# A change to a kernel

A Trainium2 kernel in raw Bass. Each change is traced through the code before it is run; then its result is given, and at the end why.

## The inputs

From the reference program:

~~~python
D_MODEL = 1024
BATCH = 1
SEQ = 512
DEPTH = 1
N_HEADS = 16
HEAD_DIM = 64
N_KV_GROUPS = 4
HEADS_PER_GROUP = N_HEADS // N_KV_GROUPS
CMP_BLOCK = 32
CMP_STRIDE = 16
CMP_HIDDEN = 256
SEL_BLOCK = 64
N_SELECT = 16
WINDOW = 512
NSA_Q_BLOCK = 64
FORCE = 1e4
CONV_DIM = D_MODEL
CONV_WIDTH = 3
N_MEM = 256
MEM_HEADS = 4
MEM_HEAD_DIM = D_MODEL // MEM_HEADS
REL_BUCKETS = 32
REL_MAX_DIST = 128
D_FF = 2816
EPS = 1e-6
NEG = -1e30
NSA_WIDTH = N_HEADS * HEAD_DIM
KV_WIDTH = N_KV_GROUPS * HEAD_DIM
MEM_WIDTH = MEM_HEADS * MEM_HEAD_DIM
IN_SPLITS = (NSA_WIDTH, 6 * KV_WIDTH, 3 * N_HEADS, 3 * CONV_DIM, MEM_WIDTH, 3 * D_MODEL)
IN_WIDTH = NSA_WIDTH + 6 * KV_WIDTH + 3 * N_HEADS + 3 * CONV_DIM + MEM_WIDTH + 3 * D_MODEL
DEPTH_2 = 2
HEAD_DIM_2 = D_MODEL // N_HEADS
HD = N_HEADS * HEAD_DIM_2
D_FF_2 = ((8 * D_MODEL + 3 * 256 - 1) // (3 * 256)) * 256
PLE_DIM = 256
BLOCK_Q = 128
N_A = DEPTH_2 // 2
N_B = DEPTH_2 - N_A
_drawn_inputs = setup_inputs
def setup_inputs(seed=0):
    out = dict(first_inputs(seed))
    for name, value in second_inputs(seed + 1).items():
        if name != "x":
            out[name + "_2"] = value
    return out
def setup_inputs(seed=0):
    import zlib
    import numpy as np
    out = dict(_drawn_inputs(seed))
    spreads = {}
    factors = {'q_norm_g': 8.0,
     'k_norm_g': 8.0,
     'cmp_pe_k': 8.0,
     'cmp_pe_v': 4.69,
     'conv_b': 5.753,
     'mem_norm_g': 8.0,
     'mem_q_norm_g': 8.0,
     'mem_k_norm_g': 8.0,
     'ffn2_norm_g': 3.076,
     'attn_norm_g_2': 3.402,
     'shared_norm_g_2': 4.027,
     'shared_b_f_2': 5.988,
     'shared_k_norm_g_2': 8.0,
     'fox_q_norm_g_2': 8.0,
     'ple_norm_g_2': 46.756,
     'ffn_norm_g_2': 4.469}
    for name, (base, spread) in spreads.items():
        noise = np.random.default_rng([zlib.crc32(name.encode()), seed]).standard_normal(out[name].shape)
        drawn = base * np.exp(spread * noise) if base else spread * noise
        out[name] = __import__('jax').numpy.asarray(drawn.astype(out[name].dtype))
    for name, factor in factors.items():
        out[name] = (out[name] * factor).astype(out[name].dtype)
    return out
~~~

## The kernel

This version passes the check below. Parts that the changes do not touch are left out, as marked.

~~~python
from contextlib import ExitStack
import concourse.bass as bass
import numpy as np
from concourse import mybir
F32 = mybir.dt.float32
F32R = mybir.dt.float32r
ACT = mybir.ActivationFunctionType
ALU = mybir.AluOpType
AX = mybir.AxisListType
P = 128
D = 1024
S = 512
NCH = D // P
# ... lines 14 to 18 left out
NMEM = 256
# ... lines 20 to 29 left out
STREAM = [
    ("ffn0_in", 44, K8), ("ffn0_out", 16, K11),
    ("qkv0", 20, K8), ("qmem", 8, K8), ("memkv", 16, K8), ("gnsa", 8, K8), ("conv", 32, K8),
# ... lines 33 to 55 left out
SPLITS = [("ffn0_norm", 8), ("ffn0", NF), ("mix_norm", 8), ("mem_norm", 8), ("gmem", 8),
# ... lines 57 to 60 left out
MEANS = ["ffn0", "mix", "mem", "ffn1", "attn0", "ffn2", "ple0", "shared", "ffn3", "ple1"]
VEC = {}
_at = 0
for _name, _n in [("ffn0", 8), ("mix", 8), ("ffn1", 8), ("attn0", 8), ("attn1", 8), ("shared", 8),
                  ("ffn2", 8), ("ffn3", 8), ("ple0", 8), ("ple1", 8), ("mem", 8), ("convw", 24), ("convb", 8),
# ... lines 66 to 72 left out
for _name, _n in [("ident", 128), ("mean_d", 128), ("mean_head", 128), ("mean_mem", 128),
                  ("neg_tri", 128), ("neg_ones", 128), ("below", 128), ("cum", 512), ("causal", 512)]:
    CON[_name] = _at
    _at += _n
NCON = _at
def build(nc, w8, w11, x_t, mem_t, p_t, vec_d, con_d, wg_d, wf_d, cw1_d, cw2_d, rel_d, hot_d, aug_d, out_t, stop=99):
    es = ExitStack()
    with es:
# ... lines 81 to 83 left out
        def sem(name):
            if name not in sems:
                sems[name] = es.enter_context(nc.semaphore(name))
            return sems[name]
        x = sb("x", [P, NCH, S])
        a_hi = sb("a_hi", [P, NCH, S], F32R)
        a_lo = sb("a_lo", [P, NCH, S], F32R)
# ... lines 91 to 99 left out
        con = sb("con", [P, NCON])
# ... lines 101 to 104 left out
        mask_r = sb("mask_r", [P, P], F32R)
        ident_r = sb("ident_r", [P, P], F32R)
        def cst(name, n=P, p=P):
            return con[0:p, CON[name]:CON[name] + n]
        def vcol(name, k=0, n=1):
            return vec[:, VEC[name] + k:VEC[name] + k + n]
        ident = cst("ident")
# ... lines 112 to 118 left out
        with ExitStack() as ph:
            q_t = sb("q_t", [P, NCH, S], F32, ph)
            with ExitStack() as ph2:
                cw1 = [sb(f"cw1{i}", [P, 8, 256], F32, ph2) for i in range(2)]
            mixed = sb("mixed", [P, NCH, S], F32, ph)
            with ExitStack() as ph2:
# ... lines 125 to 129 left out
                with ExitStack() as ph3:
# ... lines 131 to 135 left out
                    wg_raw = sb("wg_raw", [P, NCH * 48], F32, ph3)
                    wg_hi = sb("wg_hi", [P, NCH * 48], F32R, ph3)
                    wg_lo = sb("wg_lo", [P, NCH * 48], F32R, ph3)
# ... lines 139 to 145 left out
            with ExitStack() as ph2:
                with ExitStack() as ph3:
                    memx = sb("memx", [P, NCH, NMEM], F32, ph3)
                    m_hi = sb("m_hi", [P, NCH, NMEM], F32R, ph3)
                    m_lo = sb("m_lo", [P, NCH, NMEM], F32R, ph3)
                with ExitStack() as ph3:
                    om = sb("om", [P, NCH, S], F32, ph3)
# ... lines 153 to 155 left out
                sb("phase_pad", [P, 3 * NCH * NMEM], F32, ph2)
                with ExitStack() as ph3:
                    km = sb("km", [P, NCH, NMEM], F32, ph3)
                    vm = sb("vm", [P, 2, D], F32, ph3)
                    mprob = [sb(f"mprob{i}", [P, NMEM], F32, ph3) for i in range(2)]
                    mprob_t = sb("mprob_t", [P, 2, S], F32, ph3)
                with ExitStack() as ph3:
                    b_hi = sb("b_hi", [P, NCH, S], F32R, ph3)
                    b_lo = sb("b_lo", [P, NCH, S], F32R, ph3)
        with ExitStack() as ph:
            q2 = sb("q2", [P, NCH, S], F32, ph)
            k2 = sb("k2", [P, NCH, S], F32, ph)
# ... lines 168 to 174 left out
            with ExitStack() as ph2:
# ... lines 176 to 180 left out
                with ExitStack() as ph3:
                    wf_raw = sb("wf_raw", [P, NCH * NH], F32, ph3)
                    wf_hi = sb("wf_hi", [P, NCH * NH], F32R, ph3)
                    wf_lo = sb("wf_lo", [P, NCH * NH], F32R, ph3)
                    fl = sb("fl", [P, 3, NTT * NH], F32, ph3)
                    fcum = sb("fcum", [NH, S], F32, ph3)
        with ExitStack() as ph:
# ... lines 188 to 190 left out
            proj = sb("proj", [P, NCH, S], F32, ph)
        table_d = nc.dram_tensor("bias_table", [NH, 1024], F32)
        rows_d = nc.dram_tensor("bias_rows", [NH, P * 1024], F32)
        fcum_d = nc.dram_tensor("forget_cumsum", [NH, S], F32)
# ... lines 195 to 202 left out
        def groups(eng, name, per, body, ahead=0, first=0):
# ... lines 204 to 215 left out
        def steady(eng, body, run=None):
# ... lines 217 to 229 left out
            def wait(self, n):
                self.eng.wait_ge(self.sem, self.off + n)
# ... lines 232 to 241 left out
        split_base = {}
        q = 0
        for nm, n in SPLITS:
            split_base[nm] = q
            q += n
        tiles = {
# ... lines 248 to 253 left out
            "qmem": [("norm", q_t[:, c, :], negmq[:, c % 2:c % 2 + 1], "mean_mem", 2) for c in range(8)],
# ... lines 255 to 269 left out
        taken0, n = {}, 4
        for nm, units, nk in STREAM:
            taken0[nm] = n
# ... lines 273 to 280 left out
        z_ops = [(0, 0, 512), (1, 512, 512), (2, 1024, 256)]
        z_at = [0, 512, 1024, 896]
        p_at = [0, 128, 384, 768]
        @block.sync
        def _(eng):
            def load(u, i, k, per=4):
                v, nk = u + k, BLOCKS[u + k]
                if not (isinstance(i, int) and v + 4 * i < 4):
                    eng.wait_ge(sem("w_lo_ready"), 4 * i + v - 3)
# ... lines 290 to 295 stand in the diff
                while u + n < last_unit and BLOCKS[u + n] == BLOCKS[u]:
                    n += 1
                head = 4 if u == 0 else 0
                for k in range(head):
                    load(u, 0, k)
                its = (n - head) // 4
                def body(i, u=u + head):
                    for k in range(4):
                        load(u, i, k)
# ... lines 305 to 312 left out
        def _(eng):
            mm = eng.matmul
            def unit(u, off, dst, hi, lo, nk, start=True, stop=True, kbase=0, w0=0, parts=None):
                s = u % 2
                eng.wait_ge(sem("w_lo_ready"), u + off + 1)
                for b in range(nk):
                    w = slice((w0 + b) * P, (w0 + b + 1) * P)
                    if parts is not None:
                        eng.wait_ge(sem("lo_done"), 2 + parts + b + 1)
                    mm(dst, w_hi[s][:, w], hi[:, kbase + b], start=start and b == 0, stop=False)
                    mm(dst, w_lo[s][:, w], hi[:, kbase + b], start=False, stop=False)
                    last = mm(dst, w_hi[s][:, w], lo[:, kbase + b], start=False, stop=stop and b == nk - 1)
                return last
            def mean(name, n=S, b=4):
                eng.wait_ge(sem("sqsum_done"), mean_no[name] + 1)
                mm(bank[b][:, 0:n], cst("mean_d"), sqsum[:, 0:n], start=True, stop=True)\
                    .then_inc(sem("mean_done"), 1)
            def ffn(f, name):
                mean(f"ffn{f}")
                u, q = U0[f"ffn{f}_in"], split_base[f"ffn{f}"]
                def body(i):
                    for k in range(4):
                        if not isinstance(i, int) or i:
                            eng.wait_ge(sem("tmp_ready"), q + 2 * i + k // 2 - 1)
                        unit(u + k, 4 * i, bank[k][:, :], a_hi, a_lo, K8,
                             parts=split_base[f"ffn{f}_norm"] if k == 0 else None).then_inc(sem("unit_done"), 1)
# ... lines 339 to 350 left out
            def project(name, hi, lo, n=S, parts=None, midway=None):
                u, ts = U0[name], tiles[name]
                g, vn = norm0[name], v0[name]
                pending, ended = [], []
                def post():
                    nonlocal g, vn
                    while pending:
                        kind, t, sq = pending.pop(0)
                        if kind == "norm":
                            size = ts[t][4]
                            eng.wait_ge(sem("tile_taken"), taken0[name] + (ended[-2] + 1 if len(ended) >= 2 else 0))
                            ended.append(t)
                            eng.wait_ge(sem("square_ready"), sq + 1)
                            for j in range(size):
                                last = mm(bank[4 + g % 2][:, 0:n], cst(ts[t][3]), act_t[(sq + 1 - size + j) % 2][:, 0:n],
                                          start=j == 0, stop=j == size - 1)
                            last.then_inc(sem("head_mean"), 1)
                            g += 1
                        else:
                            eng.wait_ge(sem("tile_taken"), taken0[name] + t + 1)
                            if vn >= 2:
                                eng.wait_ge(sem("vtok_done"), vn - 1)
                            for j in range(n // P):
                                last = eng.transpose(bank[6 + vn % 2][:, j * P:(j + 1) * P],
                                                     vt[vn % 2][:, j * P:(j + 1) * P], ident)
                            last.then_inc(sem("v_turned"), 1)
                            vn += 1
                sq = sq0[name]
                for t, tile in enumerate(ts):
                    if t == 4 and midway:
                        midway()
                    eng.wait_ge(sem("tile_taken"), taken0[name] + t - 3)
                    last = unit(u + t, 0, bank[t % 4][:, 0:n], hi, lo, K8, parts=parts if t == 0 else None)
                    last.then_inc(sem("unit_done"), 1)
                    post()
                    if tile[0] == "norm":
                        sq += 1
                        if (sq - sq0[name]) % tile[4] == 0:
                            pending.append(("norm", t, sq - 1))
                    elif tile[0] == "v":
                        pending.append(("v", t, 0))
                post()
            def small(vtotal, w_hi_s, w_lo_s, n, ready, done):
                eng.wait_ge(sem(ready), 1)
                eng.wait_ge(sem("vtok_done"), vtotal)
                for tt in range(NTT):
                    t = slice(tt * P, (tt + 1) * P)
                    for b in range(NCH):
# ... lines 399 to 401 left out
                        last = mm(bank[7][:, tt * n:(tt + 1) * n], a_lo[:, b, t], w_hi_s[:, w],
                                  start=False, stop=b == NCH - 1)
                last.then_inc(sem(done), 1)
            def compress():
                eng.wait_ge(sem("root_done"), norm0["qmem"])
                eng.wait_ge(sem("gates_ready"), 1)
                for kv in range(2):
                    eng.wait_ge(sem("xc_ready"), kv + 1)
                    for half in range(2):
                        eng.wait_ge(sem(f"cw1_in{half}"), 16 * kv + 16)
                        for ht in range(2):
                            if half == 0 and kv == 1:
                                eng.wait_ge(sem("chid_ready"), 2)
                            for j in range(8):
                                last = mm(bank[4 + ht][:, 0:4 * NCMP], cw1[half][:, j, ht * P:(ht + 1) * P],
                                          xc[:, 8 * half + j], start=half == 0 and j == 0,
                                          stop=half == 1 and j == 7)
                        last.then_inc(sem("cw1_used"), 1)
                    eng.wait_ge(sem("chid_ready"), 2 * kv + 2)
                    if kv == 0:
# ... lines 422 to 428 left out
                        mm(bank[7][:, 0:2 * NCMP], cst("mean_head"), csq[:, 0, :], start=True, stop=True)\
# ... lines 430 to 452 left out
            def turn(pb, i4, n, pre):
                for i in range(4):
                    eng.wait_ge(sem(pre + "scaled"), i4 + 4 * n + i + 1)
                    eng.wait_ge(sem(pre + "copied"), i4 + 4 * n + i + 1)
                    for j in range(i + 1):
                        last = eng.transpose(bank[4 + i % 2][:, j * P:(j + 1) * P],
                                             pb[:, p_at[i] + j * P:p_at[i] + (j + 1) * P], ident)
# ... lines 460 to 466 left out
            def nsa():
# ... lines 468 to 481 left out
                def cmp_turn(c, par):
                    eng.wait_ge(sem("n_cscaled"), 2 * c + par + 1)
                    eng.wait_ge(sem("n_cadded"), 2 * c + 3)
                    for i in range(4):
                        last = eng.transpose(bank[6][0:NCMP, i * P:(i + 1) * P], cprob[:, par, i, :], ident)
# ... lines 487 to 521 left out
            def mem_attention():
                eng.wait_ge(sem("tile_taken"), taken0["memkv"] + 8)
# ... lines 524 to 526 left out
                eng.wait_ge(sem("tile_taken"), taken0["gnsa"])
# ... lines 528 to 534 left out
            def mem_scores(t):
# ... lines 536 to 538 left out
                for kc in range(2):
                    last = mm(bank[4 + t % 2][:, 0:NMEM], q_t[:, 2 * mh + kc, i * P:(i + 1) * P],
                              km[:, 2 * mh + kc, :], start=kc == 0, stop=kc == 1)
                last.then_inc(sem("m_scored"), 1)
            def mem_turn(t):
# ... lines 544 to 546 left out
                for kt in range(2):
                    last = eng.transpose(bank[6 + t % 2][:, kt * P:(kt + 1) * P], mprob[t % 2][:, kt * P:(kt + 1) * P], ident)
# ... lines 549 to 559 left out
            def tiles_by_four(name, hi, lo, count, base, parts=None):
                u = U0[name]
                def body(i):
                    for k in range(4):
                        eng.wait_ge(sem(count), base + 4 * i + k - 3)
                        unit(u + k, 4 * i, bank[k][:, :], hi, lo, K8, parts=parts if k == 0 else None).then_inc(sem("unit_done"), 1)
                groups(eng, name, 4, body)
            def stick_breaking():
# ... lines 568 to 574 left out
                def scores(i, e):
# ... lines 576 to 580 left out
                    for j in range(4):
                        mm(z(p, j), ks2[b][r, j * P:(j + 1) * P], qs2[b][r, j * P:S], start=j < 3, stop=False,
                           skip_group_check=True)
                        last = mm(z(p, j)[:, 0:P], mask_r[:, :], ident_r[:, :], start=False, stop=False,
                                  skip_group_check=True)
                    last.then_inc(sem("s_z"), 1)
                def sums(i, e):
                    p = e % 2
                    eng.wait_ge(sem("s_soft"), 4 * i + e + 1)
                    for j in range(4):
                        for jj in range(j, 4):
                            last = mm(z(p, j)[:, (jj - j) * P:S - j * P], cst("neg_tri" if jj == j else "neg_ones"),
# ... lines 593 to 604 left out
                eng.wait_ge(sem("tile_taken"), taken0["sb_qkv"] + 24)
# ... lines 606 to 621 left out
            def forget_cumsum():
                eng.wait_ge(sem("log_f"), 1)
                for tt in range(NTT):
                    last = mm(bank[7][0:NH, tt * P:S], fl[:, 1, tt * NH:(tt + 1) * NH], cst("cum", S - tt * P),
                              start=tt == 0, stop=tt == NTT - 1, skip_group_check=True)
                last.then_inc(sem("fcum_raw"), 1)
            def forgetting():
# ... lines 629 to 636 left out
                eng.wait_ge(sem("tile_taken"), taken0["fox_q"] + 8)
# ... lines 638 to 653 left out
            def ple(n):
                name = f"ple{n}"
                mean(name)
                u = U0[name + "_proj"]
                eng.wait_ge(sem("p_split"), n + 1)
                for t in range(8):
                    eng.wait_ge(sem("tile_taken"), taken0[name + "_proj"] + t - 3)
                    last = unit(u + t // 4, 0, bank[t % 4][:, :], p_hi, p_lo, 2, w0=2 * (t % 4))
                    if t % 4 == 3:
                        last.then_inc(sem("unit_done"), 1)
                eng.wait_ge(sem("tile_taken"), taken0[name + "_proj"] + 8)
                tiles_by_four(name + "_gate", a_hi, a_lo, "x_done", x0[name + "_gate"], split_base[name + "_norm"])
            bias_table()
            eng.wait_ge(sem("const_in"), 16)
# ... lines 668 to 673 stand in the diff
            compress()
            if stop < 2:
                return
            nsa()
            if stop < 3:
                return
            eng.wait_ge(sem("n_out_taken"), 9)
            project("qmem", a_hi, a_lo, midway=lambda: mean("mem", NMEM, 7))
            project("memkv", m_hi, m_lo, NMEM, parts=split_base["mem_norm"])
            mem_attention()
            eng.wait_ge(sem("m_out_taken"), 8)
            tiles_by_four("gnsa", a_hi, a_lo, "tile_taken", taken0["gnsa"])
            tiles_by_four("conv", a_hi, a_lo, "tile_taken", taken0["conv"])
            tiles_by_four("gmem", a_hi, a_lo, "tile_taken", taken0["gmem"])
            tiles_by_four("wo0", b_hi, b_lo, "x_done", x0["wo0"], split_base["gmem"])
# ... lines 689 to 691 left out
            mean("attn0")
            project("sb_qkv", a_hi, a_lo, parts=split_base["attn0_norm"])
# ... lines 694 to 702 left out
            mean("shared")
            project("fox_kv", a_hi, a_lo, parts=split_base["shared_norm"])
            small(v0["fox_q"], wf_hi, wf_lo, NH, "wf_split", "f_raw")
            forget_cumsum()
            project("fox_q", a_hi, a_lo, parts=split_base["attn1_norm"])
# ... lines 708 to 715 left out
        def _(eng):
# ... lines 717 to 721 left out
            def split(v, i, per):
# ... lines 723 to 726 left out
                act(w_hi[v % 2][:, 0:nk * P], raw[v % 4][:, 0:nk * P], ACT.Copy).then_inc(sem("w_hi_ready"), 1)
            def ahead(name, i, k, per):
                v = U0[name] + k + 2
                if isinstance(i, int):
                    v += i * per
                    if v < last_unit:
                        split(v, 0, per)
                else:
                    split(v, i, per)
            def root(name, n=S, b=4):
                log_exp_tables()
# ... lines 738 to 746 stand in the diff
                if mean:
                    root(name, n)
                high_parts(f"{name}_norm", hi, n)
            def ffn(f):
                norm(f"ffn{f}", a_hi)
                u, q = U0[f"ffn{f}_in"], split_base[f"ffn{f}"]
                def body(i):
                    for k in range(4):
# ... lines 755 to 757 left out
                            eng.wait_ge(sem("tmp_ready"), q + 2 * i + k // 2 - 1)
                            act(act_t[k // 2][:, :], bank[k][:, :], ACT.Silu).then_inc(sem("silu_done"), 1)
                        else:
                            h = 2 * i + k // 2
                            eng.wait_ge(sem("tmp_ready"), q + h + 1)
                            act(col(h_hi, h), tmp[k // 2][:, :], ACT.Copy).then_inc(sem("hi_done"), 1)
# ... lines 764 to 768 left out
            def project(name, n=S, midway=None):
                u, ts, g, vn, sq = U0[name], tiles[name], norm0[name], v0[name], sq0[name]
                pending, ended = [], []
                def post():
                    nonlocal g, vn
                    while pending:
                        kind, t = pending.pop(0)
                        if kind == "norm":
                            eng.wait_ge(sem("head_mean"), g + 1)
                            eng.wait_ge(sem("tile_taken"), taken0[name] + (ended[-2] + 1 if len(ended) >= 2 else 0))
                            ended.append(t)
                            own(act(tmp[g % 2][:, 0:n], bank[4 + g % 2][:, 0:n], ACT.Ln, bias=epsc[:, 0:1]))
                            act(tmp[g % 2][:, 0:n], tmp[g % 2][:, 0:n], ACT.Exp, scale=-0.5).then_inc(sem("root_done"), 1)
                            g += 1
                        else:
                            eng.wait_ge(sem("v_turned"), vn + 1)
                            dst, c = ts[t][1], ts[t][2]
                            act(dst[:, 0:n // P, c * P:(c + 1) * P],
                                bank[6 + vn % 2][:, 0:n].rearrange("p (t n) -> p t n", n=P), ACT.Copy)\
                                .then_inc(sem("vtok_done"), 1)
# ... lines 789 to 796 stand in the diff
                            eng.wait_ge(sem("head_mean"), need)
                        eng.wait_ge(sem("unit_done"), u + t + 1)
                        act(act_t[sq % 2][:, 0:n], bank[t % 4][:, 0:n], ACT.Square).then_inc(sem("square_ready"), 1)
                        sq += 1
                    post()
                    if tile[0] == "norm" and (sq - sq0[name]) % tile[4] == 0:
                        pending.append(("norm", t))
                    elif tile[0] == "v":
                        pending.append(("v", t))
                post()
# ... lines 807 to 813 left out
            def copies(pt, heads, n, pre):
                for i in range(4):
                    eng.wait_ge(sem(pre + "turned"), 4 * heads + 4 * n + i + 1)
                    eng.wait_ge(sem(pre + "valued"), heads + n + 1)
                    act(pt[:, 0:i + 1, i * P:(i + 1) * P],
                        bank[4 + i % 2][:, 0:(i + 1) * P].rearrange("p (j n) -> p j n", n=P), ACT.Copy)\
                        .then_inc(sem(pre + "copied"), 1)
            def nsa():
# ... lines 822 to 824 left out
                def ccopy(c, par):
                    eng.wait_ge(sem("n_cturned"), 2 * c + par + 1)
                    eng.wait_ge(sem("n_cvalued"), 2 * c + par + 1)
                    act(cprob_t[0:NCMP, :], bank[6][0:NCMP, :], ACT.Copy).then_inc(sem("n_ccopied"), 1)
# ... lines 829 to 843 left out
            def mem_attention():
                def exp(t):
# ... lines 846 to 848 left out
                    act(mprob[t % 2][:, :], bank[4 + t % 2][:, 0:NMEM], ACT.Exp, scale=-1.0, bias=stat[:, t:t + 1],
                        accum_out=stat[:, 16 + t:17 + t]).then_inc(sem("m_exped"), 1)
                def copy(t):
# ... lines 852 to 855 left out
                    act(mprob_t[:, :, i * P:(i + 1) * P], bank[6 + t % 2][:, 0:NMEM].rearrange("p (k n) -> p k n", n=P),
                        ACT.Copy).then_inc(sem("m_copied"), 1)
# ... lines 858 to 863 left out
            def gate_tiles(name, count, base, high=None):
                u = U0[name]
                def high_part(i, k):
                    eng.wait_ge(sem("tmp_ready"), base + 4 * i + k + 1)
                    act(col(high, 4 * i + k), tmp[k % 2][:, :], ACT.Copy).then_inc(sem("hi_done"), 1)
# ... lines 869 to 879 left out
            def conv():
                u = U0["conv"]
                def body(i):
                    for k in range(4):
                        ahead("conv", i, k, 4)
                        if k == 0:
                            eng.wait_ge(sem("unit_done"), u + 4 * i + 1)
                            eng.wait_ge(sem("tile_taken"), taken0["conv"] + 4 * i)
                            act(cb[:, :], bank[0][:, :], ACT.Copy).then_inc(sem("gates_copied"), 1)
                        if k == 1:
                            eng.wait_ge(sem("unit_done"), u + 4 * i + 2)
                            act(act_t[0][:, :], bank[1][:, :], ACT.Copy).then_inc(sem("gates_copied"), 1)
# ... lines 892 to 895 left out
            def stick_breaking():
# ... lines 897 to 912 left out
                def out(c):
                    eng.wait_ge(sem("s_valued"), 2 * c + 3)
                    act(col(a_hi, c), bank[6][:, :], ACT.Copy).then_inc(sem("s_out_hi"), 1)
# ... lines 916 to 929 left out
            def forgetting():
                exps(fprob[0], 0, 0, "f_", 0)
                exps(fprob[1], 0, 1, "f_", 1)
                def body(i, end):
                    for e in range(4):
# ... lines 935 to 939 left out
                        if e % 2:
                            c = 2 * i + e // 2
                            eng.wait_ge(sem("f_valued"), 2 * c + 3)
                            act(col(a_hi, c), bank[7][:, :], ACT.Copy).then_inc(sem("f_out_hi"), 1)
                loop(eng, 0, 3, lambda i: body(i, False))
                body(3, True)
            def ple(n):
                name = f"ple{n}"
                eng.wait_ge(sem("p_in"), 16 * n + 16)
                act(p_hi[:, :, :], p_raw[:, :, :], ACT.Copy).then_inc(sem("p_hi_done"), 1)
                norm(name, a_hi)
# ... lines 951 to 967 stand in the diff
            project("qkv0")
            eng.wait_ge(sem("wg_in"), 16)
            act(wg_hi[:, :], wg_raw[:, :], ACT.Copy).then_inc(sem("wg_hi_done"), 1)
            eng.wait_ge(sem("gates_raw"), 1)
            act(gates[:, :, :], bank[7][:, 0:NTT * 48].rearrange("p (t n) -> p t n", n=48), ACT.Sigmoid)\
                .then_inc(sem("gates_ready"), 1)
            for kv in range(2):
                if kv == 0:
# ... lines 976 to 983 left out
                    eng.wait_ge(sem("kcmp_mean"), 1)
                    own(act(csq[:, 1, :], bank[7][:, 0:2 * NCMP], ACT.Ln, bias=epsc[:, 0:1]))
                    act(csq[:, 1, :], csq[:, 1, :], ACT.Exp, scale=-0.5).then_inc(sem("kcmp_root"), 1)
                else:
                    eng.wait_ge(sem("vcmp_raw"), 1)
                    act(vcmp[0:NCMP, :], bank[6][0:NCMP, 0:256], ACT.Copy).then_inc(sem("vcmp_done"), 1)
            if stop < 2:
                return
# ... lines 992 to 1001 stand in the diff
            gate_tiles("gnsa", "tile_taken", taken0["gnsa"])
            conv()
            eng.wait_ge(sem("tile_taken"), taken0["gmem"])
            gate_tiles("gmem", "tmp_ready", split_base["gmem"], b_hi)
            groups(eng, "wo0", 4, lambda i: [ahead("wo0", i, k, 4) for k in range(4)], 2)
            ffn(1)
            if stop < 4:
                return
            norm("attn0", a_hi)
            project("sb_qkv")
# ... lines 1012 to 1020 left out
            project("fox_kv")
            eng.wait_ge(sem("wf_in"), 16)
            act(wf_hi[:, :], wf_raw[:, :], ACT.Copy).then_inc(sem("wf_hi_done"), 1)
# ... lines 1024 to 1027 left out
            norm("attn1", a_hi, mean=False)
            project("fox_q")
# ... lines 1030 to 1036 left out
        def _(eng):
            own = Link(eng, "vector_step")
            def wait(name, n):
                eng.wait_ge(sem(name), n)
            def square(c, first=False):
                if first:
                    own(eng.tensor_tensor(sqsum[:, :], x[:, c, :], x[:, c, :], ALU.mult))
                else:
                    own(eng.tensor_tensor(sqtmp[:, :], col(x, c), col(x, c), ALU.mult))
                    own(eng.tensor_tensor(sqsum[:, :], sqsum[:, :], sqtmp[:, :], ALU.add))
            def refine(y, v, t):
# ... lines 1048 to 1054 stand in the diff
                    refine(rstd[:, 0:n], bank[b][:, 0:n], sqtmp[:, 0:n])
                if used:
                    wait("unit_done", used)
                def rest(k):
# ... lines 1059 to 1072 stand in the diff
                own(eng.memset(sqsum[:, :], 0.0))
                def body(i):
                    for k in range(4):
                        wait("unit_done", u + 4 * two * i + two * (k + 1))
                        eng.scalar_tensor_tensor(out=col(x, 4 * i + k), in0=bank[k][:, :], scalar=factor,
                                                 in1=col(x, 4 * i + k), op0=ALU.mult, op1=ALU.add)\
                            .then_inc(sem("x_done"), 1)
                        wait("x_done", xb + 4 * i + k + 1)
                        square(4 * i + k)
                own.loop(0, 2, 8, body)
                eng.sem_inc(sem("sqsum_done"), 1)
            def ffn(f, used):
                normalize(f"ffn{f}", x, f"ffn{f}", a_hi, a_lo, S, used)
                u, q = U0[f"ffn{f}_in"], split_base[f"ffn{f}"]
                def body(i):
                    for j in range(2):
# ... lines 1089 to 1091 left out
                        wait("lo_done", q + h + 1)
                        eng.tensor_tensor(tmp[j][:, :], act_t[j][:, :], bank[2 * j + 1][:, :], ALU.mult)\
                            .then_inc(sem("tmp_ready"), 1)
                        wait("hi_done", q + h + 1)
                        eng.tensor_tensor(col(h_lo, h), tmp[j][:, :], col(h_hi, h).bitcast(F32), ALU.subtract)\
                            .then_inc(sem("lo_done"), 1)
                loop(eng, 0, NF // 2, body)
                update(f"ffn{f}_out", 0.5 if f < 2 else 1.0)
            def project(name, n=S, midway=None):
                u, ts, g, vn = U0[name], tiles[name], norm0[name], v0[name]
                group = []
                scratch = sqtmp if name in ("fox_kv", "qmem") else rstd
# ... lines 1104 to 1111 stand in the diff
                        if len(group) < tile[4]:
                            continue
                        g += 1
                        wait("root_done", g)
                        refine(tmp[(g - 1) % 2][:, 0:n], bank[4 + (g - 1) % 2][:, 0:n], scratch[:, 0:n])
                        for m in group:
                            taken(eng.scalar_tensor_tensor(out=ts[m][1], in0=bank[m % 4][:, 0:n], scalar=ts[m][2],
                                                           in1=tmp[(g - 1) % 2][:, 0:n], op0=ALU.mult, op1=ALU.mult))
                        group = []
                        continue
                    wait("unit_done", u + t + 1)
                    if tile[0] == "plain":
                        taken(eng.tensor_scalar(tile[1], b[:, :], tile[2], None, ALU.mult))
                    elif tile[0] == "v":
                        if vn >= 2:
                            wait("v_turned", vn - 1)
                        taken(eng.tensor_copy(vt[vn % 2][:, 0:n], b[:, 0:n]))
                        vn += 1
                    else:
                        _, dst, kv, pair = tile
                        for par in range(2):
                            r = slice(64 * par, 64 * par + 64)
                            eng.tensor_copy(dst[0:64, kv, 2 * pair + par, :], b[r, :])
                            last = eng.tensor_copy(dst[64:P, kv, 2 * pair + par, 0:S - 1], b[r, 1:S])
                        taken(last)
                        wait("tile_taken", taken0[name] + t + 1)
            def small_rest(lo, full, hi, ready, done):
                wait(ready, 1)
                eng.tensor_tensor(lo[:, :], full[:, :], hi[:, :].bitcast(F32), ALU.subtract).then_inc(sem(done), 1)
# ... lines 1141 to 1213 left out
            def mem_attention():
                def low(t):
                    wait("m_scored", t + 1)
                    eng.tensor_reduce(stat[:, t:t + 1], bank[4 + t % 2][:, 0:NMEM], AX.X, ALU.min)\
# ... lines 1218 to 1236 left out
            def gnsa():
                tk = taken0["gnsa"]
                def body(i):
                    for k in range(4):
                        wait("sigmoid_done", gates0["gnsa"] + 4 * i + k + 1)
                        eng.tensor_tensor(col(mixed, 4 * i + k), col(mixed, 4 * i + k), act_t[k % 2][:, :], ALU.mult)\
                            .then_inc(sem("tile_taken"), 1)
                loop(eng, 0, 2, body)
                wait("tile_taken", tk + 8)
            def conv():
                u, tk = U0["conv"], taken0["conv"]
                own(eng.memset(cu[:, 0:2], 0.0))
                def body(i):
# ... lines 1250 to 1253 left out
                    eng.tensor_tensor(cu[:, 2:S + 2], act_t[0][:, :], bank[2][:, :], ALU.mult).then_inc(sem("tile_taken"), 3)
                    wait("tile_taken", tk + 4 * i + 3)
# ... lines 1256 to 1262 left out
                    eng.tensor_tensor(cy[:, :], cy[:, :], act_t[1][:, :], ALU.mult).then_inc(sem("tile_taken"), 1)
                    wait("tile_taken", tk + 4 * i + 4)
                    own(eng.tensor_tensor(col(mixed, i), col(mixed, i), cy[:, :], ALU.add))
                own.loop(0, 8, 5, body)
            def gmem():
                q, tk = split_base["gmem"], taken0["gmem"]
                def body(i):
                    for k in range(4):
                        c = 4 * i + k
                        wait("sigmoid_done", gates0["gmem"] + c + 1)
                        eng.tensor_tensor(act_t[k % 2][:, :], act_t[k % 2][:, :], col(om, c), ALU.mult)\
                            .then_inc(sem("tile_taken"), 1)
                        wait("tile_taken", tk + c + 1)
                        wait("lo_done", q + c + 1)
                        eng.tensor_tensor(tmp[k % 2][:, :], col(mixed, c), act_t[k % 2][:, :], ALU.add)\
                            .then_inc(sem("tmp_ready"), 1)
                        wait("hi_done", q + c + 1)
                        eng.tensor_tensor(col(b_lo, c), tmp[k % 2][:, :], col(b_hi, c).bitcast(F32), ALU.subtract)\
                            .then_inc(sem("lo_done"), 1)
# ... lines 1282 to 1310 left out
            def forgetting():
                def item(i, e):
                    bias(fprob[e % 2], cst("causal", S), 16 * i, e, "f_", e % 2)
# ... lines 1314 to 1329 left out
            def ple(n, used):
# ... lines 1331 to 1334 left out
                normalize(name, x, name, a_hi, a_lo, S, used)
                u, xb = U0[name + "_proj"], x0[name + "_gate"]
                for t in range(8):
                    wait("unit_done", u + t // 4 + 1)
                    eng.tensor_copy(proj[:, t, :], bank[t % 4][:, :]).then_inc(sem("tile_taken"), 1)
                wait("tile_taken", taken0[name + "_proj"] + 8)
# ... lines 1341 to 1351 left out
            for name, n in (("x_done", 4), ("tile_taken", 4), ("lo_done", 2), ("n_biased", 4), ("f_biased", 4),
                            ("n_copied", 2), ("f_copied", 2), ("n_cadded", 1), ("n_out_taken", 1), ("s_exped", 2),
                            ("s_out_taken", 1), ("f_out_taken", 1)):
                eng.sem_inc(sem(name), n)
            eng.memset(epsc[:, :], EPS).then_inc(sem("eps_set"), 1)
            wait("table_raw", 1)
            for h in range(2):
                eng.tensor_copy(table[:, h * 512:(h + 1) * 512], bank[6 + h][0:NH, :]).then_inc(sem("table_ready"), 1)
            wait("vec_in", 16)
# ... lines 1361 to 1373 stand in the diff
            for kv in range(2):
                if kv:
                    wait("cw1_used", 2)
                last = None
                for j in range(16):
                    last = eng.tensor_scalar(xc[:, j], cc[:, kv, :, 2 * j:2 * j + 16 * NCMP - 15:16],
                                             vcol("pek" if kv == 0 else "pev", j), None, ALU.add)
                last.then_inc(sem("xc_ready"), 1)
                if kv == 0:
# ... lines 1383 to 1386 left out
                                             op0=ALU.mult, op1=ALU.mult).then_inc(sem("kcmp_done"), 1)
            if stop < 2:
                return
            nsa()
            if stop < 3:
                return
            wait("mem_in", 16)
            own(eng.memset(sqsum[:, :], 0.0))
            for c in range(NCH):
# ... lines 1396 to 1402 stand in the diff
            conv()
            gmem()
            update("wo0", 1.0)
            ffn(1, U0["wo0"])
            if stop < 4:
                return
            normalize("attn0", x, "attn0", a_hi, a_lo, S, U0["sb_qkv"])
            project("sb_qkv")
# ... lines 1411 to 1418 left out
            normalize("shared", x, "shared", a_hi, a_lo, S, U0["fox_kv"])
            project("fox_kv")
# ... lines 1421 to 1426 left out
            normalize("attn1", x, "attn1", a_hi, a_lo, S, U0["fox_q"], mean=False)
            wait("fcum_raw", 1)
            eng.tensor_copy(fcum[:, :], bank[7][0:NH, :]).then_inc(sem("fcum_ready"), 1)
            project("fox_q")
# ... lines 1431 to 1437 left out
        def _(eng):
            def rest(v, i):
                nk = BLOCKS[v]
                eng.wait_ge(sem("w_hi_ready"), v + 4 * i + 1)
                eng.tensor_tensor(w_lo[v % 2][:, 0:nk * P], raw[v % 4][:, 0:nk * P],
                                  w_hi[v % 2][:, 0:nk * P].bitcast(F32), ALU.subtract).then_inc(sem("w_lo_ready"), 1)
            def rests(a, b):
                b = min(b, last_unit)
                while a < b:
# ... lines 1447 to 1449 left out
                    def body(i, a=a):
                        for k in range(4):
                            rest(a + k, i)
                    loop(eng, 0, n // 4, body)
                    for v in range(a + n // 4 * 4, a + n):
                        rest(v, 0)
# ... lines 1456 to 1462 left out
            for h in range(0, NH, 4):
                src = bass.AP(tensor=table_d, offset=h * 1024, ap=[[1024, 4], [0, P], [1, 1024]])
                dst = rows_d[h:h + 4, :].rearrange("h (p n) -> h p n", n=1024)
                eng.dma_start(dst, src).then_inc(sem("rows_stored"), 16)
# ... lines 1467 to 1472 left out
            for half in range(2):
                eng.dma_start(cw1[half][:, :, :], cw1_d[half]).then_inc(sem(f"cw1_in{half}"), 16)
            rests(U0["qkv0"] + 2, U0["qmem"] + 2)
            for half in range(2):
                eng.wait_ge(sem("cw1_used"), half + 1)
                eng.dma_start(cw1[half][:, :, :], cw1_d[2 + half]).then_inc(sem(f"cw1_in{half}"), 16)
# ... lines 1479 to 1485 left out
            def head_strip(par, h):
                src = rows_d[bass.ds(h, 1), 127:127 + P * 1023].rearrange("a (p n) -> p (a n)", n=1023)
                eng.dma_start(strip[:, par, :], src[:, 0:STRIP]).then_inc(sem(f"n_strips{par}"), 16)
# ... lines 1489 to 1504 left out
            eng.dma_start(memx[:, :, :], mem_t).then_inc(sem("mem_in"), 16)
            rests(U0["qmem"] + 2, U0["sb_qkv"] + 14)
# ... lines 1507 to 1526 left out
            eng.wait_ge(sem("tile_taken"), taken0["sb_qkv"] + 10)
# ... lines 1528 to 1534 left out
            eng.wait_ge(sem("tile_taken"), taken0["sb_qkv"] + 24)
# ... lines 1536 to 1552 left out
            def forget_rows(c, b):
                src = fcum_d[bass.ds(2 * c, 2), :].rearrange("(a h) n -> a h n", a=1)
                eng.dma_start(augq[b][0:1, :, :], src).then_inc(sem(f"f_aug{b}"), 16)
                eng.dma_start(augk[b][1:2, :, :], src).then_inc(sem(f"f_aug{b}"), 16)
# ... lines 1557 to 1566 left out
            eng.wait_ge(sem("tile_taken"), taken0["fox_q"] + 1)
            qk(0, 0)
            rests(U0["fox_q"] + 6, U0["fox_o"] + 2)
            eng.wait_ge(sem("tile_taken"), taken0["fox_q"] + 8)
# ... lines 1571 to 1579 left out
def constants():
    con = np.zeros((P, NCON), np.float32)
    r, c = np.arange(P)[:, None], np.arange(P)[None, :]
    def put(name, v):
        con[:, CON[name]:CON[name] + v.shape[1]] = v
    put("ident", np.eye(P))
# ... lines 1586 to 1590 left out
    put("below", -BIG * (c >= r))
# ... lines 1592 to 1603 left out
    return con, hot, aug
def kernel(**inputs):
# ... lines 1606 to 1614 left out
    def ffn_out(w):
        b = blocks(w).reshape(NCH, P, 2, K11 * P)
        return b.transpose(0, 2, 1, 3).reshape(2 * NCH, P, K11 * P)
# ... lines 1618 to 1653 left out
    con, hot, aug = constants()
    def w1(w):
        return w.reshape(2, 8, P, 256).transpose(0, 2, 1, 3)
    arrays = {
        "w8": w8, "w11": w11,
        "x_t": a["x"][0].T.reshape(NCH, P, S).transpose(1, 0, 2),
        "mem_t": a["mem"][0].T.reshape(NCH, P, NMEM).transpose(1, 0, 2),
        "p_t": a["p_2"][:, 0].transpose(0, 2, 1).reshape(2, 2, P, S).transpose(0, 2, 1, 3),
        "vec": vec, "con": con,
        "wg": wg.reshape(NCH, P, 48).transpose(1, 0, 2).reshape(P, NCH * 48),
        "wf": kvf[:, 2 * D:].reshape(NCH, P, NH).transpose(1, 0, 2).reshape(P, NCH * NH),
# ... lines 1665 to 1672 left out
    out = nc.dram_tensor("out_t", (P, NCH, S), F32, kind="ExternalOutput").ap()
# ... lines 1674 to 1678 left out
~~~

## The check

Each version is built for the chip and then run in the instruction-level simulator with its race detector on. The run must end, and the outputs must be finite and agree with the reference within bounds. A version can fail by a data race, a semaphore race, a deadlock, NaN or inf, wrong values, a read of memory that it has not written, or a refusal by the build. The simulator fills memory that was never written with NaN and refuses most reads of bytes that still belong to an earlier tile. The race detector takes semaphore waits and drains, with what follows from them, as order. Queue order serves between TensorE's matmuls and transposes, except in the row-tile case below; on another engine it does not order a compute instruction's write after an earlier compute instruction's read, whatever the distance. It also counts as data races, when nothing orders them, two engines on one PSUM bank and 32-partition quadrant, reads included; two matmuls from different row tiles of one tiling mode into one bank and quadrant; and two Pool instructions in which different Q7 cores both read or both write the same 16 partitions, the cores being counted from each operand's start partition. A wait on an engine's compute instruction covers its earlier compute instructions. Most reads of SBUF or PSUM bytes last written under another tensor's name are refused, padding included.

## Change 1, to the kernel above

~~~diff
--- before.py
+++ after.py
@@ -290,6 +290,8 @@
                 src = (w8 if nk == K8 else w11)[bass.ds(PLACE[v] + 4 * i, 1)]
                 eng.dma_start(raw[v % 4][:, 0:nk * P], src.rearrange("a p n -> p (a n)"))\
                    .then_inc(sem(f"w_raw{v % 4}"), 16)
+            for c in range(0, NCH, 2):
+                eng.dma_start(x[:, c:c + 2, :], x_t[:, c:c + 2, :]).then_inc(sem(f"x_in{c // 2}"), 16)
             u = 0
             while u < last_unit:
                 n = 1
@@ -668,6 +670,7 @@
             ffn(0, "ffn0")
             if stop < 1:
                 return
+            eng.wait_ge(sem("const_rest"), 16)
             mean("mix")
             project("qkv0", a_hi, a_lo, parts=split_base["mix_norm"])
             small(v0["qmem"], wg_hi, wg_lo, 48, "wg_split", "gates_raw")
@@ -738,9 +741,9 @@
                 eng.wait_ge(sem("mean_done"), mean_no[name] + 1)
                 own(act(rstd[:, 0:n], bank[b][:, 0:n], ACT.Ln, bias=epsc[:, 0:1]))
                 act(rstd[:, 0:n], rstd[:, 0:n], ACT.Exp, scale=-0.5).then_inc(sem("rstd_ready"), 1)
-            def high_parts(name, hi, n=S):
+            def high_parts(name, hi, n=S, chunks=range(NCH)):
                 q = split_base[name]
-                for k in range(NCH):
+                for k in chunks:
                     eng.wait_ge(sem("tmp_ready"), q + k + 1)
                     act(hi[:, k, :], tmp[k % 2][:, 0:n], ACT.Copy).then_inc(sem("hi_done"), 1)
             def norm(name, hi, n=S, mean=True):
@@ -789,8 +792,8 @@
                             vn += 1
                 for t, tile in enumerate(ts):
                     ahead(name, 0, t, 4)
-                    if t == 4 and midway:
-                        midway()
+                    if t in (4, 6) and midway:
+                        midway(t // 2 - 2)
                     if tile[0] == "norm":
                         need = g + sum(kind == "norm" for kind, _ in pending) - (1 if tile[4] == 1 else 0)
                         if need >= 1:
@@ -951,17 +954,18 @@
                 for k in range(2):
                     ahead(name + "_proj", 0, k, 4)
                 gate_tiles(name + "_gate", "x_done", x0[name + "_gate"])
-            eng.dma_start(x[:, :, :], x_t).then_inc(sem("x_in"), 16)
             eng.dma_start(vec[:, :], vec_d).then_inc(sem("vec_in"), 16)
-            eng.dma_start(con[:, :], con_d).then_inc(sem("const_in"), 16)
-            eng.wait_ge(sem("const_in"), 16)
-            act(mask_r[:, :], cst("below"), ACT.Copy).then_inc(sem("masks"), 1)
-            act(ident_r[:, :], ident, ACT.Copy).then_inc(sem("masks"), 1)
+            eng.dma_start(con[:, 0:2 * P], con_d[:, 0:2 * P]).then_inc(sem("const_in"), 16)
+            eng.dma_start(con[:, 2 * P:], con_d[:, 2 * P:]).then_inc(sem("const_rest"), 16)
             eng.wait_ge(sem("eps_set"), 1)
             split(0, 0, 4)
             split(1, 0, 4)
             eng.wait_ge(sem("table_stored"), 16)
             ffn(0)
+            eng.wait_ge(sem("const_in"), 16)
+            eng.wait_ge(sem("const_rest"), 16)
+            act(mask_r[:, :], cst("below"), ACT.Copy).then_inc(sem("masks"), 1)
+            act(ident_r[:, :], ident, ACT.Copy).then_inc(sem("masks"), 1)
             if stop < 1:
                 return
             norm("mix", a_hi)
@@ -992,10 +996,11 @@
             nsa()
             if stop < 3:
                 return
-            def mem_norm():
-                root("mem", NMEM, 7)
-                high_parts("mem_norm", m_hi, NMEM)
-                eng.wait_ge(sem("lo_done"), 2 + split_base["mem_norm"] + 8)
+            def mem_norm(half):
+                if half == 0:
+                    root("mem", NMEM, 7)
+                high_parts("mem_norm", m_hi, NMEM, range(4 * half, 4 * half + 4))
+                eng.wait_ge(sem("lo_done"), 2 + split_base["mem_norm"] + 4 * half + 4)
             project("qmem", midway=mem_norm)
             project("memkv", NMEM)
             mem_attention()
@@ -1048,7 +1053,7 @@
                 own(eng.scalar_tensor_tensor(out=t, in0=v, scalar=EPS, in1=y, op0=ALU.add, op1=ALU.mult))
                 own(eng.scalar_tensor_tensor(out=t, in0=t, scalar=-0.5, in1=y, op0=ALU.mult, op1=ALU.mult))
                 own(eng.scalar_tensor_tensor(out=y, in0=t, scalar=1.5, in1=y, op0=ALU.add, op1=ALU.mult))
-            def normalize(name, src, gain, hi, lo, n, used, mean=True, b=4):
+            def normalize(name, src, gain, hi, lo, n, used, mean=True, b=4, chunks=range(NCH)):
                 q = split_base[f"{name}_norm"]
                 if mean:
                     wait("rstd_ready", mean_no[name] + 1)
@@ -1059,14 +1064,14 @@
                     wait("hi_done", q + k + 1)
                     eng.tensor_tensor(lo[:, k, :], tmp[k % 2][:, 0:n], hi[:, k, :].bitcast(F32), ALU.subtract)\
                         .then_inc(sem("lo_done"), 1)
-                for k in range(NCH):
+                for k in chunks:
                     wait("lo_done", q + k + 1)
                     eng.scalar_tensor_tensor(out=tmp[k % 2][:, 0:n], in0=src[:, k, :], scalar=vcol(gain, k),
                                              in1=rstd[:, 0:n], op0=ALU.mult, op1=ALU.mult)\
                         .then_inc(sem("tmp_ready"), 1)
-                    if k:
+                    if k > chunks[0]:
                         rest(k - 1)
-                rest(NCH - 1)
+                rest(chunks[-1])
             def update(name, factor, per=4):
                 u, xb = U0[name], x0[name]
                 two = UNITS[name] // NCH
@@ -1104,8 +1109,9 @@
                 def taken(ins):
                     ins.then_inc(sem("tile_taken"), 1)
                 for t, tile in enumerate(ts):
-                    if t == 3 and midway:
-                        midway()
+                    if t in (3, 5) and midway:
+                        wait("tile_taken", taken0[name] + t - 1)
+                        midway(t // 2 - 1)
                     b = bank[t % 4]
                     if tile[0] == "norm":
                         group.append(t)
@@ -1361,13 +1367,15 @@
             own(eng.tensor_scalar(negq[:, :], vcol("qn"), -HD ** -0.5, None, ALU.mult))
             own(eng.tensor_scalar(negfq[:, :], vcol("fq"), -HD ** -0.5, None, ALU.mult))
             own(eng.tensor_scalar(negmq[:, :], vcol("mq", 0, 2), -256 ** -0.5, None, ALU.mult))
-            wait("x_in", 16)
             for c in range(NCH):
+                if c % 2 == 0:
+                    wait(f"x_in{c // 2}", 16)
                 square(c, c == 0)
             eng.sem_inc(sem("sqsum_done"), 1)
             ffn(0, 0)
             if stop < 1:
                 return
+            wait("const_rest", 16)
             normalize("mix", x, "mix", a_hi, a_lo, S, U0["qkv0"])
             project("qkv0")
             small_rest(wg_lo, wg_raw, wg_hi, "wg_hi_done", "wg_split")
@@ -1396,7 +1404,8 @@
                 own(eng.tensor_tensor(sqtmp[:, 0:NMEM], memx[:, c, :], memx[:, c, :], ALU.mult))
                 own(eng.tensor_tensor(sqsum[:, 0:NMEM], sqsum[:, 0:NMEM], sqtmp[:, 0:NMEM], ALU.add))
             eng.sem_inc(sem("sqsum_done"), 1)
-            project("qmem", midway=lambda: normalize("mem", memx, "mem", m_hi, m_lo, NMEM, 0, b=7))
+            project("qmem", midway=lambda half: normalize("mem", memx, "mem", m_hi, m_lo, NMEM, 0, half == 0, 7,
+                                                          range(4 * half, 4 * half + 4)))
             project("memkv", NMEM)
             mem_attention()
             gnsa()
~~~

### Trace

1. The diff, in order.
   - SP: four DMAs load `x` in pairs of chunks, on `x_in0` to `x_in3`, ahead of the weight stream.
   - PE: waits `const_rest` before `mean("mix")`.
   - ACT: `high_parts` gains `chunks`; `midway` runs at t = 4 and 6 with argument 0 and 1.
   - ACT start: the `x` DMA is gone; `con` is loaded as columns 0:256 (`const_in`) and the rest (`const_rest`); the mask copies move behind `ffn(0)`.
   - ACT `mem_norm(half)`: root in half 0 only, four chunks per half, and a `lo_done` wait per half.
   - DVE: `normalize` gains `chunks`; `midway` runs at t = 3 and 5 after a `tile_taken` wait.
   - DVE start: pairwise `x_in` waits, and a `const_rest` wait before `mix`.
   - DVE `qmem` passes the halves.

2. Are all bytes of `x` loaded before they are read? c = 0, 2, 4, 6 write chunks 0-1, 2-3, 4-5, 6-7, each with 16 on its own semaphore. DVE waits `x_in0` at c = 0, `x_in1` at c = 2, `x_in2` at c = 4 and `x_in3` at c = 6, then squares. Each semaphore has one DMA, so 16 means that all its data landed, as the Trainium skill's DMA page states. The later reads in `normalize("ffn0", ...)` are on DVE after all four waits. SP waits for nothing before these DMAs, so it cannot block there.

3. Does the split of `con` leave an early reader uncovered? `ident` is columns 0:128 and `mean_d` is 128:256. PE waits `const_in` 16 before `ffn(0)`, whose `mean` reads only `mean_d`. `mean_head` starts at 256; its first printed PE reader is in `project("qkv0")`, after the `const_rest` wait. The two DMAs write disjoint columns. DVE's printed `con` reader is `cst("causal", S)`, far behind its own wait. The body of `bias_table()` is left out; in both versions it precedes the `const_in` wait.

4. Removed waits on ACT: `const_in` before the masks and `split(0, 0, 4)`. The splits read `raw`, not `con`. The mask copies now follow both const waits, and `below` lies in the second part. `ident_r` and `mask_r` are read in `stick_breaking`, and `masks` still receives its two increments long before; ACT reaches them without needing anything from that phase. Pool follows ACT through `w_hi_ready`, and the `qkv0` splits made inside `project` come after ACT's const waits. No cycle arises, because these DMAs were issued earlier on ACT itself.

5. Arguments. `normalize("mem", memx, "mem", m_hi, m_lo, NMEM, 0, half == 0, 7, range(...))` binds used = 0, mean = half == 0, b = 7 and chunks. DVE's `t // 2 - 1` gives 0 at t = 3 and 1 at t = 5. ACT's `t // 2 - 2` gives 0 at 4 and 1 at 6. PE keeps its zero-argument `midway()` at t = 4. All agree.

6. Is DVE's new wait reachable? `tile_taken` starts at 4 and `taken0` starts at 4, so the value is `taken0` plus tiles taken. `qmem` groups have two tiles. At t = 3 the group (0,1) is done, value `taken0` + 2, wait + 2. At t = 5 groups (0,1) and (2,3) are done, value + 4, wait + 4. Both are exact, from DVE's own completed instructions.

7. Half 0 and the `tmp` slots. ACT posts group (0,1) at its t = 2, and group (2,3) only after the square of t = 4, hence after `midway(0)`. DVE has consumed group (0,1), and the new wait covers its last reads of `tmp`, whichever parity `norm0["qmem"]` has. With q = `split_base["mem_norm"]`, `lo_done` stands at q + 2. k = 0 waits q + 1, k = 3 waits q + 4 after two rests: q + 2 + 2 = q + 4. `rest(3)` brings q + 6. ACT's half 0 wait is 2 + q + 4 = q + 6, so its Ln for group (2,3) cannot overwrite a `tmp` that DVE still reads.

8. Half 1. DVE enters at t = 5 with group (2,3) taken and waited for. k = 4 waits `lo_done` q + 5 (rest 2 freed `tmp[0]`), k = 5 waits q + 6 (rest 3 freed `tmp[1]`). `if k > chunks[0]` skips `rest(3)` at k = 4, so it is not done twice; k = 5 does `rest(4)`, k = 7 does `rest(6)`, then `rest(7)`. The total is q + 10, which is ACT's wait 2 + q + 8. ACT enters at t = 6 before posting group (4,5), whose Ln comes after that wait. The slot is safe under either parity.

9. Does `rstd` survive between the halves? Between them DVE handles group (2,3) with `scratch` = `sqtmp` for `qmem`, and ACT's `root` runs only in half 0. `rstd` stays intact. `memkv` takes `rstd` as scratch later; the k = 7 read raised `tmp_ready`, ACT's copy waited for it, and DVE waited for `hi_done` q + 8, which orders that write after the read.

10. Can the three engines lock? PE t = 4: `mean` needs only `sqsum_done`; the unit needs tile 0 taken. PE then sums group (2,3), whose squares ACT made at t = 2 and 3. DVE at t = 3 waits for `rstd_ready`; ACT reaches it at t = 4. After half 0, ACT's square of tile 4 needs `head_mean` for group (2,3), which PE gives behind unit 4. ACT posts the root and DVE takes tiles 2 and 3. PE t = 6 needs tile 2 taken, true before DVE's half 1. ACT at t = 5 needs unit 5, which needed only tile 1. ACT's `ahead` at t = 6 may need unit 6 at most (the body of `split` is left out), and that unit does not depend on half 1. PE's group (4,5) waits `taken0` + 2, already there. ACT then serves half 1, and DVE's t = 5 group follows. No cycle.

11. PSUM: bank 7 is read by ACT's Ln, then by DVE's refine behind `rstd_ready`, in half 0 only. Half 1 touches no PSUM. Bank 7's next printed writer is a `memkv` value transpose, behind a `tile_taken` that DVE raises later.

12. Forecast. The riskiest new access is DVE's half 1 write of `tmp` between two head groups; it is closed by `wait("tile_taken", taken0[name] + t - 1)` together with ACT's `lo_done` wait per half. Every count traced matches and every moved `con` or `x` read has its wait. What remains is the left-out lines, such as an unprinted use of `con` or `x_in`. A pass is expected.

Verdict before the run: it passes the check (chance of passing: 88 in 100).

### Result

The version passed the check.

## Why change 1 passed

A near version failed with a data race:

~~~text
RaceCondition: Single-core race (core 0)
WRITE(tmp1) without proper synchronization with prior op READ(tmp1) which is DVE instruction #996, but this WRITE is only synchronized with DVE instructions through #994.
Prior Instruction I-12898 : DVE TensorScalarPtr out=[dt.float32@q_t_set+1536:[[4096, 128], [1, 512]]] in=[dt.float32@bank3_set:[[512, 128], [1, 512]], dt.float32@negmq_set+1:[[2, 128], [1, 1]], dt.float32@tmp1_set:[[512, 128], [1, 512]]] op0=AluOpType.mult reverse0=False op1=AluOpType.mult reverse1=False apply_transpose=False is_tensor_scalar_addr=False is_scalar_tensor_tensor=True is_tensor_tensor_scan=False negate_second_output=False  update:S[tile_taken]++1
[cut]
~~~

From that version to this one:

~~~diff
--- before.py
+++ after.py
@@ -1111,4 +1111,5 @@
                 for t, tile in enumerate(ts):
                     if t in (3, 5) and midway:
+                        wait("tile_taken", taken0[name] + t - 1)
                         midway(t // 2 - 1)
                     b = bank[t % 4]
~~~

The easiest break is the second half of the memory norm, entered at t = 5 with `half == 0` false. It skips the `rstd_ready` wait and the `own(...)` chain of `refine(rstd[:, 0:n], ...)`. Its k = 5 write of `tmp[1]` waits only for `lo_done` q + 6, raised by `rest(3)`, which precedes the reads of head group (2,3).

The line that orders it is `wait("tile_taken", taken0[name] + t - 1)`. At t = 5 it asks for `taken0` + 4, reached when tiles 0 to 3 are taken.

The near version lacks only that line. Its message names the prior read: DVE #996, with `bank3`, `negmq` + 1 and output `q_t` + 1536 = 3 × 512. That is tile 3 reading `tmp1`. Synchronization reached only #994, before it, likely the group's last `own` step in `refine`. The write is cut from the message, and is likely k = 5 of half 1.

The rule comes from the check and the message: off TensorE, queue order does not order a compute instruction's write after an earlier compute instruction's read. In half 0 the `rstd` refine runs after group (0,1), so waits on its `own` steps likely cover those reads too; the body of `Link` is partly left out.

On a chip. No chip run of this version is shown, and a pass in the simulator leaves that open.

The trace in hindsight. The forecast was right. Steps 7 and 8 decided it, with step 12 naming the `tile_taken` wait as what closes the half 1 write of `tmp`. The recount agrees: `taken0` + 2 at t = 3 and + 4 at t = 5; `lo_done` from q + 2 to q + 6 to q + 10. The near run settles the parity that step 7 left open: group (2,3) uses `tmp1`, so k = 5 is the likely clash. The pass settles, for the simulator, the doubt over left-out uses of `con` and `x_in`. Step 3 left the body of `bias_table()` open, and step 10's "may need unit 6 at most" rested on the left-out body of `split`.

To carry over. When a VectorE routine is split into parts and a later part skips the opening waits and refine chain, check each scratch buffer it rewrites against the engine's own latest reads, and find a wait on a semaphore raised by those reads or by a later compute instruction of that engine, or by another engine after it had waited for one of these, or an explicit drain behind those reads.
